# A change to a kernel

A Trainium2 kernel in Tile. Each change is traced through the code before it is run; then its result is given, and at the end why.

## The inputs

From the reference program:

~~~python
D_MODEL = 1024
BATCH = 1
SEQ = 256
DEPTH = 2
HEAD_DIM = 64
NSA_HEADS = 8
NSA_KV_GROUPS = 2
NSA_HPG = NSA_HEADS // NSA_KV_GROUPS
MOBA_HEADS = 8
CMP_STRIDE = 16
CMP_LEN = 2 * CMP_STRIDE
CMP_HIDDEN = 128
SEL_BLOCK = 64
SEL_TOPK = 16
WINDOW = 512
MOBA_BLOCK = 256
MOBA_TOPK = 3
Q_CHUNK = 128
ROPE_THETA = 10000.0
D_FF = -(-8 * D_MODEL // (3 * 256)) * 256
NEG = -1e30
FORCE_SCORE = 1e4
NSA_QW = NSA_HEADS * HEAD_DIM
NSA_KVW = NSA_KV_GROUPS * HEAD_DIM
NSA_GATEW = NSA_HEADS * 3
MOBA_W = MOBA_HEADS * HEAD_DIM
BRANCH_GATEW = 2 * D_MODEL
IN_SPLITS = (NSA_QW, NSA_KVW, NSA_KVW, NSA_KVW, NSA_KVW, NSA_KVW, NSA_KVW, NSA_GATEW, MOBA_W, MOBA_W, MOBA_W, BRANCH_GATEW)
IN_COLS = NSA_QW + 6 * NSA_KVW + NSA_GATEW + 3 * MOBA_W + BRANCH_GATEW
kernel_name = "nsa_moba_gated_hybrid_trunk"
_drawn_inputs = setup_inputs
def setup_inputs(seed: int = 0) -> dict:
    key = jax.random.key(seed)
    ks = jax.random.split(key, 24)
    def nrm(k, shape, s):
        return jax.random.normal(k, shape, jnp.float32) * s
    L, D, DH = DEPTH, D_MODEL, HEAD_DIM
    positions = (jnp.arange(SEQ, dtype=jnp.int32)[None, :] +
                 jax.random.randint(ks[2], (BATCH, 1), 0, 1024, dtype=jnp.int32)).astype(jnp.int32)
    return {
        "x": nrm(ks[0], (BATCH, SEQ, D), 1.0),
        "c": nrm(ks[1], (BATCH, D), 1.0),
        "positions": positions,
        "w_ada": nrm(ks[3], (L, D, 6 * D), 0.5 * D ** -0.5),
        "b_ada": nrm(ks[4], (L, 6 * D), 0.02),
        "norm_mix": 1.0 + nrm(ks[5], (L, D), 0.02),
        "norm_ffn": 1.0 + nrm(ks[6], (L, D), 0.02),
        "w_in": nrm(ks[7], (L, D, IN_COLS), D ** -0.5),
        "nsa_q_gain": 1.0 + nrm(ks[8], (L, DH), 0.02),
        "nsa_k_gain": 1.0 + nrm(ks[9], (L, DH), 0.02),
        "nsa_cmp_pe": nrm(ks[10], (L, CMP_LEN, DH), 0.1),
        "nsa_cmp_k_w1": nrm(ks[11], (L, CMP_LEN * DH, CMP_HIDDEN), (CMP_LEN * DH) ** -0.5),
        "nsa_cmp_k_w2": nrm(ks[12], (L, CMP_HIDDEN, DH), CMP_HIDDEN ** -0.5),
        "nsa_cmp_v_w1": nrm(ks[13], (L, CMP_LEN * DH, CMP_HIDDEN), (CMP_LEN * DH) ** -0.5),
        "nsa_cmp_v_w2": nrm(ks[14], (L, CMP_HIDDEN, DH), CMP_HIDDEN ** -0.5),
        "moba_q_gain": 1.0 + nrm(ks[15], (L, DH), 0.02),
        "moba_k_gain": 1.0 + nrm(ks[16], (L, DH), 0.02),
        "w_up_nsa": nrm(ks[17], (L, NSA_QW, D), NSA_QW ** -0.5),
        "w_up_moba": nrm(ks[18], (L, MOBA_W, D), MOBA_W ** -0.5),
        "w_out": nrm(ks[19], (L, D, D), D ** -0.5),
        "w_ffn_in": nrm(ks[20], (L, D, 2 * D_FF), D ** -0.5),
        "w_ffn_out": nrm(ks[21], (L, D_FF, D), D_FF ** -0.5),
    }
def setup_inputs(seed=0):
    import zlib
    import numpy as np
    out = dict(_drawn_inputs(seed))
    spreads = {}
    factors = {'norm_mix': 8.0,
     'norm_ffn': 6.443,
     'nsa_q_gain': 8.0,
     'nsa_k_gain': 8.0,
     'nsa_cmp_pe': 8.0,
     'moba_q_gain': 8.0,
     'moba_k_gain': 8.0}
    for name, (base, spread) in spreads.items():
        noise = np.random.default_rng([zlib.crc32(name.encode()), seed]).standard_normal(out[name].shape)
        drawn = base * np.exp(spread * noise) if base else spread * noise
        out[name] = __import__('jax').numpy.asarray(drawn.astype(out[name].dtype))
    for name, factor in factors.items():
        out[name] = (out[name] * factor).astype(out[name].dtype)
    return out
~~~

## The kernel

This version passes the check below. Parts that the changes do not touch are left out, as marked.

~~~python
from collections import deque
import concourse.bass as bass
import concourse.tile as tile
from concourse import mybir
from concourse.masks import make_identity
F32 = mybir.dt.float32
F32R = mybir.dt.float32r
BF16 = mybir.dt.bfloat16
I32 = mybir.dt.int32
AF = mybir.ActivationFunctionType
ALU = mybir.AluOpType
AX = mybir.AxisListType
# ... lines 13 to 71 left out
def AP(x):
    return x.ap() if isinstance(x, Ref) else x
def cols(x):
    n = 1
    for d in AP(x).shape[1:]:
        n *= d
    return n
class Op:
    def __init__(self, no, alts, key):
        self.no, self.alts, self.key = no, alts, key
        self.preds, self.succs, self.acc, self.new = {}, [], [], []
        self.bytes = 0
        self.level = 0.0
        self.stage, self.first, self.boost = None, False, 0.0
        self.func, self.loads = None, None
    def rank(self, e):
        return self.level + self.boost + (FIRST if self.first and e != "PE" else 0.0)
FIRST = 1000.0
LAT = {"PE": 0.24, "DVE": 0.09, "ACT": 0.09, "POOL": 0.2, "SP": 0.0, "Q": 0.0}
TABLES = ((AF.Exp, AF.Tanh), (AF.Sin,), (AF.Silu, AF.Sin, AF.Tanh), (AF.Ln, AF.Exp))
SIZE = {F32: 4, F32R: 4, BF16: 2, I32: 4}
# ... lines 93 to 100 stand in the diff
    def slots(self, kind, aps, cells=None, psum=False):
        self.kinds[kind] = Kind([Slot(a, cells[i] if cells else [Cell()]) for i, a in enumerate(aps)], psum)
    def val(self, kind, view=lambda a: a, dt=None, spare=False):
        k = self.kinds[kind]
        v = Val(k, view, kind, dt)
        v.spare = spare
        k.queue.append(v)
        self.allvals.append(v)
        return Ref(v, lambda a: a)
    def touch(self, op, ref, write):
        if not isinstance(ref, Ref):
            return
        v, part = ref.val, ref.part or ()
        if v.ops == 0:
            assert write, "read before it is written"
            op.new.append(v)
        keep = []
        for h in v.hist:
            o, p, w = h
            n = min(len(p), len(part))
            if p[:n] == part[:n] and (w or write) and o is not op:
                op.preds[o.no] = o
            if not (write and p[:len(part)] == part):
                keep.append(h)
        keep.append((op, part, write))
        v.hist = keep
        if v not in op.acc:
            op.acc.append(v)
            v.ops += 1
    def ahead(self, on=True):
        prog = self
        class Ahead:
            def __enter__(self):
                self.was, prog.first = prog.first, prog.first or on
            def __exit__(self, *a):
                prog.first = self.was
        return Ahead()
    def op(self, alts, reads, writes, nbytes=0):
# ... lines 139 to 141 left out
        else:
            op = Op(len(self.ops), alts, self.key)
            op.bytes, op.stage, op.first, op.boost = nbytes, self.stage, self.first, self.boost
            self.ops.append(op)
# ... lines 146 to 150 left out
    def burst(self):
        prog = self
        class Burst:
            def __enter__(self):
                prog.open = Op(len(prog.ops), {"PE": (0.0, [])}, prog.key)
                prog.ops.append(prog.open)
                prog.open.stage, prog.open.boost = prog.stage, prog.boost
# ... lines 158 to 160 left out
    def levels(self):
        for op in self.ops:
            for p in op.preds.values():
                p.succs.append(op)
        soft = {}
        for k in self.kinds.values():
            vs = list(k.queue)
            n = len(k.slots)
            for a, b in zip(vs, vs[n:]):
                if a.hist and b.hist:
                    last = max(h[0].no for h in a.hist)
                    first = b.first.no
                    if last < first:
                        soft.setdefault(last, []).append(self.ops[first])
        for op in reversed(self.ops):
            c = min(c for c, _ in op.alts.values()) + (op.bytes / 385e3 + 2.0 if op.bytes else 0.0)
            e = next(iter(op.alts))
# ... lines 178 to 180 left out
            for s in soft.get(op.no, ()):
                best = max(best, s.level)
            op.level = best + c + op.key
    def order(self):
# ... lines 185 to 194 left out
        free = {e: 0.0 for e in LAT}
        dma = 0.0
        ready = [op for op in self.ops if not npred[op.no]]
        out = []
        eps = {"PE": 0.08, "DVE": 0.05, "ACT": 0.05, "POOL": 0.05, "SP": 0.0, "Q": 0.0}
        ends = self.ended = {}
        table = ()
        def place(op):
# ... lines 203 to 207 left out
            for v in op.new:
                k = v.kind
                i = taken.get(id(k), 0)
# ... lines 211 to 227 left out
                picks.append(best[1])
            return t, picks
        loads = deque(op.no for op in self.ops if "SP" in op.alts)
        issued = set()
        left = len(self.ops)
        while left:
# ... lines 234 to 236 left out
            while loads and loads[0] in issued:
                loads.popleft()
            for op in ready:
                if "SP" in op.alts and op.no != loads[0] and self.ops[loads[0]].stage == "lead":
# ... lines 241 to 244 left out
                for e, (c, _) in op.alts.items():
                    est = max(free[e], pl[0],
                              max((f if q == e else f + LAT[q] for f, q in rt[op.no].values()), default=0.0))
                    per.setdefault(e, []).append((est, op, pl[1], c))
            self.done, self.ready = out, ready
            assert per, "stuck"
            for e, cs in per.items():
                t0 = min(c[0] for c in cs)
                if e == "SP":
                    pick = min(cs, key=lambda c: (max(c[0], free[e] + 0.3), c[1].no))
                else:
                    pick = max((c for c in cs if c[0] <= t0 + eps[e]), key=lambda c: (c[1].rank(e), -c[1].no))
                    if pick[3] > 1.0 and e != "PE":
                        soon = [c for c in cs if c[0] < t0 + self.WAIT * pick[3]
                                and c[1].rank(e) > pick[1].rank(e) + 5.0]
                        if soon:
                            pick = min(soon, key=lambda c: (c[0], -c[1].rank(e)))
                if best is None or pick[0] < best[0]:
                    best = (pick[0], e, pick[1], pick[2], pick[3])
            t, e, op, picks, c = best
            if len(op.alts) > 1:
                done = {x: next(y[0] for y in per[x] if y[1] is op) + op.alts[x][0] for x in op.alts}
                e = min(done, key=lambda x: done[x] + self.BIAS.get(x, 0.0))
                c = op.alts[e][0]
                t = done[e] - c
            for v, s in zip(op.new, picks):
                v.kind.queue.popleft()
                v.slot, v.placed = s, True
                for cell in s.cells:
                    cell.busy = True
            if e == "PE" and self.filler:
                f = self.fill(free[e], t)
# ... lines 277 to 282 stand in the diff
                table = next(x for x in TABLES if op.func in x)
                t = max(t, free[e] + 1.28)
            if op.bytes:
                free[e] = t + c
                if e == "SP":
                    dma = max(dma, t + c + 0.5) + op.bytes / 385e3
                    end = dma + 2.0
                else:
                    end = t + c + 6.5
            else:
                free[e] = t + c
                end = t + c
            ends[op.no] = end
            for v in op.acc:
                v.left -= 1
                v.end = max(v.end, end + LAT[e])
                if v.left == 0:
                    for cell in v.slot.cells:
                        cell.busy, cell.free_at = False, v.end
            ready.remove(op)
            if e == "SP":
                issued.add(op.no)
            for s in op.succs:
                npred[s.no] -= 1
                rt[s.no][op.no] = (end, e if not op.bytes else "SP")
                if not npred[s.no]:
                    ready.append(s)
            out.append((t, e, op))
        self.rt, self.ends = rt, ends
        self.span = max(ends.values())
        self.trace = [(t, e, op, op.alts[e][0]) for t, e, op in out]
        return out
    def fill(self, t0, t1):
        z = self.zeros.val
# ... lines 317 to 324 stand in the diff
        bank = self.filler[min(banks)[1]][1]
        zs = self.zeros
        op = Op(-1, {"PE": (n * cost, [lambda: self.nc.tensor.matmul(
            bank.rearrange("p (a b) -> p a b", b=P), AP(zs), AP(zs)[:, None, :].to_broadcast([P, 4, P]),
            start=True, stop=True)] * n)}, 0.0)
        op.stage = "fill"
        return t0, op
    def emit(self):
        for t, e, op in self.order():
            for v in op.new:
                v.settle()
            for f in op.alts[e][1]:
                f()
class Engines:
    def __init__(self, prog):
        self.p, self.nc = prog, prog.nc
    def raw(self, eng, cost, fn, reads, writes):
        self.p.op({eng: (cost, [fn])}, reads, writes)
    @staticmethod
    def _psum(*rs):
        return any(isinstance(r, Ref) and r.val.kind.psum for r in rs)
    def _vec(self, engs, n, two, fn, reads, writes, psum=False, extra=0.0):
        alts = {}
        for e in engs:
            if e == "DVE":
# ... lines 350 to 354 left out
    def tt(self, out, a, b, op, engs=("DVE",)):
        self._vec(engs, cols(out), True, lambda v: v.tensor_tensor(AP(out), AP(a), AP(b), op=op), [a, b], [out])
    def stt(self, out, a, s, b, op0, op1, accum=None):
        kw = {} if accum is None else {"accum_out": accum}
        n = cols(out)
        self._vec(("DVE",), n, True,
# ... lines 361 to 363 left out
    def ttr(self, out, a, b, op0, op1, init, accum):
        self._vec(("DVE",), cols(out), True,
                  lambda v: v.tensor_tensor_reduce(AP(out), AP(a), AP(b), 1.0, init, op0, op1, AP(accum)),
                  [a, b], [out, accum], extra=0.08)
    def ts(self, out, a, s1, s2, op0, op1=None, engs=("DVE",)):
# ... lines 369 to 372 left out
    def copy(self, out, a, engs=("DVE",)):
        self._vec(engs, cols(out), False, lambda v: v.tensor_copy(AP(out), AP(a)), [a], [out], psum=self._psum(a))
    def reduce(self, out, a, op, negate=False):
        kw = {"negate": True} if negate else {}
        self._vec(("DVE",), cols(a), True, lambda v: v.tensor_reduce(AP(out), AP(a), op=op, axis=AX.X, **kw),
                  [a], [out])
    def recip(self, out, a):
        self._vec(("DVE",), cols(out), True, lambda v: v.reciprocal(AP(out), AP(a)), [a], [out])
    def act(self, out, a, func, scale=None, bias=None, accum=None, late=()):
        kw, reads = {}, [a]
        c = (0.17 if self._psum(a) else 0.215) + cols(out) / 1200
        if scale is not None:
            kw["scale"] = scale
            reads.append(scale)
            c += 0.08 if isinstance(scale, Ref) else 0.0
        if bias is not None:
            kw["bias"] = bias
            reads.append(bias)
            c += 0.08
        writes = [out]
        if accum is not None:
            kw["accum_out"] = accum
            writes.append(accum)
            c += 0.2
        op = self.p.op({"ACT": (c, [lambda: self.nc.scalar.activation(AP(out), AP(a), func,
                                                                      **{k: AP(x) for k, x in kw.items()})])},
                       reads + list(late), writes)
        if any(func in x for x in TABLES):
            op.func = func
    def evac(self, out, a):
        n = cols(out)
        self.p.op({"ACT": (0.17 + n / 1200, [lambda: self.nc.scalar.activation(AP(out), AP(a), AF.Copy)]),
                   "DVE": (0.155 + n / 960, [lambda: self.nc.vector.tensor_copy(AP(out), AP(a))])}, [a], [out])
    def mm(self, out, lhsT, rhs, start, stop, cost=None):
        if cost is None:
            n = cols(rhs)
            full = str(AP(lhsT).dtype) == str(F32)
            cost = (4 * n / 2400 + 0.006) if full else n / 2400 + 0.0135
        self.p.op({"PE": (cost, [lambda: self.nc.tensor.matmul(AP(out), AP(lhsT), AP(rhs), start=start, stop=stop)])},
                  [lhsT, rhs], [out])
    def tr(self, out, a, ident):
        self.p.op({"PE": (0.109, [lambda: self.nc.tensor.transpose(AP(out), AP(a), AP(ident))])}, [a, ident], [out])
    def dma(self, out, src, q="SP", least=60000):
        o = AP(out)
        n = SIZE[o.dtype]
        for d in o.shape:
            n *= d
        eng = {"SP": self.nc.sync, "POOL": self.nc.gpsimd}[q]
        self.p.op({q: (0.07 if q == "SP" else 0.6, [lambda: eng.dma_start(AP(out), AP(src))])},
# ... lines 422 to 428 stand in the diff
BOOST = {"nsa": (40.0, 30.0), "moba": (10.0, 0.0)}
OUT_TURNS = [(0, 0, 0), (1, 0, 0), (0, 0, 1), (0, 1, 0), (1, 1, 0), (1, 0, 1), (0, 1, 1), (1, 1, 1)]
FFN_TURNS = [(c, k, t) for t in range(2) for c, k in ((0, 0), (1, 0), (0, 1), (1, 1))]
def trunk_kernel(tc, pools, A):
    nc = tc.nc
    cp, ps, dr = pools
    L = A["w_in"].shape[0]
    D = A["x"].shape[-1]
    S = A["x"].shape[-2]
    DH = 64
    NT = S // P
    KD = D // P
    DFF = A["w_ffn_out"].shape[1]
    KF = DFF // P
    x_in = A["x"].rearrange("b s d -> (b s) d")
    out = A["out"].rearrange("b s d -> (b s) d")
    R = Program(nc)
    E_ = Engines(R)
    tt, stt, ttr, ts, act, evac, mm, tr, dma = (E_.tt, E_.stt, E_.ttr, E_.ts, E_.act, E_.evac, E_.mm, E_.tr, E_.dma)
    def tiles(kind, n, shape, dt=F32):
        R.slots(kind, [cp.tile(list(shape), dt, name=f"{kind}{i}", tag=f"{kind}{i}") for i in range(n)])
# ... lines 450 to 454 left out
    R.filler = [(c[0], b) for c, b in zip(bc, banks)]
    for kind, ids in (("acc", (0, 1, 2)), ("s", (3, 4)), ("y", (5,)), ("t", (6, 7)), ("n", (0, 1, 2, 3, 4, 5))):
        R.slots(kind, [banks[i] for i in ids], [bc[i] for i in ids], psum=True)
# ... lines 458 to 463 left out
        R.kinds[kind] = Kind([Slot(first, [big[i]], fresh(i), i in spare) for i in ids], inturn=inturn)
# ... lines 465 to 499 left out
    NV = 2 * L * KD + L * 6 * KD + L * 16
    vecs = const("vecs", [P, NV + 3])
    rows = const("rows", [P, 32 + 256 * L])
    posi = vecs.of("pos")[:, NV:NV + 3].bitcast(I32)
    inv = rows.of("inv")[:, :32]
    gvec = [rows.of("g")[:, 32 + 256 * l:32 + 256 * (l + 1)] for l in range(L)]
    normT = vecs.of("norm")[:, :2 * L * KD].rearrange("p (a l k) -> p a l k", a=2, l=L)
    bT = vecs.of("b")[:, 2 * L * KD:8 * L * KD].rearrange("p (l s k) -> p l s k", l=L, s=6)
    peT = vecs.of("pe")[:, 8 * L * KD:NV].rearrange("p (l j) -> p l j", l=L)
# ... lines 509 to 519 left out
    def pool_memset(v, val, eng="POOL"):
        e = {"POOL": nc.gpsimd, "DVE": nc.vector}[eng]
        E_.raw(eng, 0.2, lambda: e.memset(AP(v), val), [], [v])
    ada, mods = {}, {}
    def ada_tiles(l):
        if l not in ada:
            r, mod = {}, {}
            for nm, kind in (("m", 0), ("f", 3)):
                v = const(f"mod_{nm}{l}", [P, 2, KD])
                mod[kind] = v
                r["sh_" + nm] = v[:, 0]
                r["A_" + nm] = v[:, 1]
            ada[l], mods[l] = r, mod
        return mods[l], ada[l]
    def ada_dot(w, col):
        stt(w, w, 0.5, crow, ALU.mult, ALU.mult, accum=col)
    def ada_mod(l, k0, ks, part=None):
        v = mods[l][k0].of(part)
        tt(v[:, :, ks], v[:, :, ks], bT[:, l, k0:k0 + 2, ks], ALU.add)
        tt(v[:, 1, ks], v[:, 1, ks], normT[:, k0 // 3, l, ks], ALU.mult)
    def ada_rows(l, kind, k, col):
        aw = R.val("aw")
        dma(aw, A["w_ada"][l, kind * D + k * P:kind * D + (k + 1) * P])
        ada_dot(aw, col)
    def ada_all():
        for l, nm in ((0, "g_m"), (0, "f"), (0, "g_f"), (1, "m"), (1, "g_m"), (1, "f"), (1, "g_f")):
            mod, _ = ada_tiles(l)
            if nm in ("m", "f"):
                kind = {"m": 0, "f": 3}[nm]
                for k in range(KD):
                    for j in range(2):
                        ada_rows(l, kind + j, k, mod[kind].of((j, k))[:, j, k:k + 1])
                        if (k, j) == (KD - 1, 1):
                            ada_mod(l, kind, slice(0, KD))
                        yield
                continue
            kind = {"g_m": 2, "g_f": 5}[nm]
            gcol = small(KD, "gcol", 2)
            for k in range(KD):
                ada_rows(l, kind, k, gcol.of(k)[:, k:k + 1])
                if k == KD - 1:
                    tt(gcol, gcol, bT[:, l, kind], ALU.add)
                    ada[l][nm + "_col"] = gcol
                yield
    ada_it = ada_all()
    ada_due = [0.0]
    def gate(l, nm):
        while nm + "_col" not in ada.get(l, {}):
            next(ada_it)
        gcol = ada[l][nm + "_col"]
        g = ada[l][nm] = R.val("gbc")[:, :D]
        for hf in range(2):
            bt = R.val("t")
            with R.burst():
                if hf == 0:
                    R.touch(R.open, g, True)
                for j in range(4):
                    c = 4 * hf + j
                    tr(bt[:, j * P:(j + 1) * P], gcol[:, c:c + 1].to_broadcast([P, P]), ident)
            evac(g.of(hf)[:, hf * 512:(hf + 1) * 512], bt)
    def ada_pace(n):
        ada_due[0] += n
        while ada_due[0] >= 1.0:
            ada_due[0] -= 1.0
            next(ada_it, None)
    PACE = [0.0]
    class Unit:
        whole = None
    def split_unit(raw, kt, n, spare=False):
        w = kt * n
# ... lines 590 to 592 left out
        with R.ahead():
            act(hi, raw, AF.Copy)
# ... lines 595 to 599 left out
    def load_unit(src, kt, n, whole=False, spare=False):
        raw = R.val("raw", spare=spare)
        dma(raw[:, :kt * n].rearrange("p (k n) -> p k n", k=kt), src.rearrange("(k p) n -> p k n", p=P))
# ... lines 603 to 620 left out
    def split_into(hi, lo, src, scale=None):
        if scale is None:
            act(hi, src, AF.Copy)
            tt(lo, src, hi.bitcast(F32), ALU.subtract)
        else:
            act(hi, src, AF.Copy, scale=scale)
            stt(lo, src, scale, hi.bitcast(F32), ALU.mult, ALU.subtract)
        return [(hi[:, j * P:(j + 1) * P], lo[:, j * P:(j + 1) * P]) for j in range(4)]
    def quarter(v, i, *path):
        for p_ in path:
            v = v.of(p_)
        return v[:, i * 512:(i + 1) * 512]
    def rstd_of(ss, n, mul, add, tag):
# ... lines 634 to 636 left out
        E_.raw("POOL", 1.1 + 0.13 * n, lambda: nc.gpsimd.tensor_tensor(AP(r), AP(r), AP(mh), op=ALU.pow), [r, mhalf], [r])
        return r
    def h_rstd(t, log):
# ... lines 640 to 642 left out
        for i in range(2):
            xi, si, xo = x[t].of(i)[:, i * 512:(i + 1) * 512], s2.of(i)[:, i:i + 1], xr[i]
            R.op({"ACT": (0.84, [(lambda o, a, b: lambda: nc.scalar.activation(AP(o), AP(a), AF.Square, accum_out=AP(b)))
                                 (xo, xi, si)]),
                  "DVE": (0.77, [(lambda o, a, b: lambda: nc.vector.scalar_tensor_tensor(
# ... lines 648 to 655 left out
        else:
            ts(r, s1, 1.0 / D, b, ALU.mult, ALU.add)
            E_.raw("POOL", 0.6, lambda: nc.gpsimd.tensor_tensor(AP(r), AP(r), AP(mhalf), op=ALU.pow), [r, mhalf], [r])
        return xr, r
    def log_soon(late):
        R.boost = 1000.0
        op = R.op({"ACT": (1.28, [lambda: nc.scalar.preload_act_table_set("natural_log_exp_and_others")])}, late, [])
        op.loads = TABLES[3]
        R.boost = 0.0
    def h_norm(t, log=True):
        xr, r = h_rstd(t, log)
        for i in range(2):
            xi, xo = x[t].of(i)[:, i * 512:(i + 1) * 512], xr[i]
            R.op({"ACT": (0.72, [(lambda o, a: lambda: nc.scalar.activation(AP(o), AP(a), AF.Copy, scale=AP(r)))(xo, xi)]),
                  "DVE": (0.45, [(lambda o, a: lambda: nc.vector.tensor_scalar(AP(o), AP(a), AP(r), None, op0=ALU.mult))
# ... lines 671 to 678 left out
    def h_chain(t, Am, SHm):
        with R.ahead():
            R.boost = HBOOST[t]
            r = h_chain_(t, Am, SHm)
            R.boost = 0.0
            return r
    def h_chain_(t, Am, SHm):
        R.stage = R.stage[:1] + "h"
# ... lines 687 to 689 left out
        for half in range(2):
# ... lines 691 to 693 left out
            hi, lo = quarter(hv_, 2 * half, half, 0), quarter(hv_, 2 * half + 1, half, 1)
            if half == 0 and t == 0:
                for k in range(4):
# ... lines 697 to 702 left out
                    res.append((u, v))
# ... lines 704 to 717 left out
    def rope_tables(l, gt):
        G = gt.rearrange("p (a d) -> p a d", d=DH)
        for t in range(3):
# ... lines 721 to 726 left out
            tt(ct[:np_].rearrange("p a (h d) -> p (a h) d", h=2), g8,
               sincos[:np_, 0, t, None, :].to_broadcast([np_, 2 * na, 32]), ALU.mult, engs=("POOL",))
            tt(st[:np_].rearrange("p a (h d) -> p a h d", h=2), gs,
               nsin[:np_, t, None, :, :].to_broadcast([np_, na, 2, 32]), ALU.mult, engs=("POOL",))
# ... lines 731 to 751 left out
    def consts():
        pool_memset(zb, 0.0, "DVE")
        E_.raw("POOL", 0.8, lambda: make_identity(nc, AP(ident)), [], [ident])
# ... lines 755 to 757 left out
        pool_memset(ones, 1.0, "DVE")
        pool_memset(mhalf, -0.5, "DVE")
    def masks():
# ... lines 761 to 765 left out
        E_.raw("POOL", 0.3, lambda: nc.gpsimd.iota(AP(ji), pattern=[[1, P]], base=0, channel_multiplier=-1), [], [ji])
        ts(maskf[:, P:], ji, 0.0, NEG, ALU.is_gt, ALU.mult)
        E_.raw("POOL", 0.6, lambda: nc.gpsimd.iota(AP(jc).rearrange("p (t h n) -> p t h n", t=NT, h=8),
# ... lines 769 to 772 left out
    def angles():
        tiles("posf", 1, [P, 3])
        posf = R.val("posf")
        E_.copy(posf, posi, engs=("POOL",))
        ang, kk, kt = (temp(96) for _ in range(3))
        a3 = ang.rearrange("p (a b) -> p a b", b=32)
        po = ("POOL",)
        tt(a3, posf[:, :, None].to_broadcast([P, 3, 32]), inv[:, None, :].to_broadcast([P, 3, 32]), ALU.mult, engs=po)
        MAGIC = 12582912.0
        ts(kk, ang, 1.0 / TWO_PI, 0.0, ALU.mult, ALU.add, engs=po)
        ts(kk, kk, MAGIC, 0.0, ALU.add, ALU.add, engs=po)
        ts(kk, kk, -MAGIC, 0.0, ALU.add, ALU.add, engs=po)
        for c in (C1, C2, C3, C4):
            ts(kt, kk, -c, 0.0, ALU.mult, ALU.add, engs=po)
            tt(ang, ang, kt, ALU.add, engs=po)
        PIF = 3.1415925
        ts(ang, ang, PIF, -PIF, ALU.min, ALU.max, engs=po)
        act(sincos[:, 1].rearrange("p a b -> p (a b)"), ang, AF.Sin)
        act(ang, ang, AF.Abs)
        ts(ang, ang, -1.0, TWO_PI / 4, ALU.mult, ALU.add, engs=po)
        act(sincos[:, 0].rearrange("p a b -> p (a b)"), ang, AF.Sin)
        ts(nsin[:, :, 0, :], sincos[:, 1], -1.0, 0.0, ALU.mult, ALU.add, engs=po)
        E_.copy(nsin[:, :, 1, :], sincos[:, 1], engs=po)
    COLS = [(512, 512), (1024, 280), (0, 512), (1304, 512)]
    NC0 = 1816
    def lead_in(bs, h, W):
        R.stage = "lead"
        cr = R.val("aw")[0:1]
        dma(cr, A["c"])
# ... lines 802 to 815 stand in the diff
            load(k)
        with R.ahead():
            consts()
        R.first = True
        for i in range(2):
            th = temp()
            ci = cr[:, i * 512:(i + 1) * 512]
            act(th[0:1], ci, AF.Tanh, scale=0.5)
            stt(th[0:1], th[0:1], 1.0, ci, ALU.add, ALU.mult)
            b = R.val("acc")
            mm(b, ones, th[0:1], True, True)
            act(crow.of(i)[:, i * 512:(i + 1) * 512], b, AF.Copy)
        xr = [h_norm(t, False) for t in range(NT)]
        xT = {}
        for q in range(4):
            b = R.val("s" if q < 2 else "t")
            with R.burst():
                for k in range(2):
                    for t in range(NT):
                        c0 = (q % 2) * 256 + k * P
                        tr(b[:, (k * NT + t) * P:(k * NT + t + 1) * P], xr[t][q // 2][:, c0:c0 + P], ident)
            xT[q] = R.val("pt" if q < 3 else "tmp")
            act(xT[q], b, AF.Copy)
        R.first = False
        for kind in (1, 4):
            ts(bT[:, :, kind], bT[:, :, kind], 1.0, None, ALU.add)
        R.key = 4.0
        angles()
        rope_tables(0, gvec[0])
        R.key = 0.0
# ... lines 846 to 850 left out
        for k in range(KD):
# ... lines 852 to 856 left out
            with R.ahead():
# ... lines 858 to 861 left out
                act(hi, d, AF.Copy)
                tt(lo, d, hi.bitcast(F32), ALU.subtract)
                for t in range(NT):
                    ts_ = slice(t * P, (t + 1) * P)
                    h[t].append((hi[:, ts_], lo[:, ts_], d[:, ts_]))
# ... lines 867 to 876 left out
    def sublayer_mix(l, h):
        W = A["w_in"][l]
# ... lines 879 to 881 left out
        ev, kv_, qv, vv, yv = (R.val(x_) for x_ in ("e", "kk", "qq", "ve", "yy"))
        E = [quarter(ev, i, i) for i in range(2)]
        kT3 = quarter(kv_, 0, "T").rearrange("p (b k) -> p b k", b=2)
        kb3 = [quarter(kv_, 1 + i, "b", i).rearrange("p (c k) -> p c k", c=2) for i in range(2)]
# ... lines 886 to 893 left out
        def post_grpA(t, b1, b2):
            R.stage = f"{l}postA"
            kvd = temp()
            act(kvd.rearrange("p (c u d) -> p c u d", u=2, d=DH),
                v3(b1[:, :256], DH)[:, :, None, :].to_broadcast([P, 4, 2, DH]), AF.Copy)
# ... lines 899 to 901 left out
            for br, src in ((0, b1[:, 256:384]), (1, b2[:, 0:128])):
                a, c = rope(src, 2, 1, t)
                tt(kk.of(br)[:, br * 128:(br + 1) * 128], a, c, ALU.add, engs=("DVE", "POOL"))
            v = R.val("vsw").rearrange("p (b c) -> p b c", b=2)
            act(v.of(0)[:, 0], b1[:, 384:512], AF.Copy)
            act(v.of(1)[:, 1], b2[:, 128:256], AF.Copy)
# ... lines 908 to 930 left out
        def post_qa(t, b):
            R.stage = f"{l}post"
# ... lines 933 to 936 left out
            tt(q.rearrange("p (c g d) -> p g c d", c=4, g=2), a.rearrange("p (g c d) -> p g c d", g=2, c=4),
               c.rearrange("p (g c d) -> p g c d", g=2, c=4), ALU.add, engs=("DVE", "POOL"))
            qaT[t] = heads_T(quarter(qv, t, t), q)
        def post_qb(t, b):
            R.stage = f"{l}post"
# ... lines 942 to 944 left out
            tt(a, a, c, ALU.add, engs=("DVE", "POOL"))
            qbT[t] = heads_T(quarter(qv, 2 + t, 2 + t), a)
        def post_kb(t, b):
            R.stage = f"{l}post"
            ss = sumsq([(b, 512)], 8, "ss8")
            a, c = rope(b, 8, 3, t)
            r = rstd_of(ss, 8, 1.0 / DH, EPS, "rkb")
            tt(a, a, c, ALU.add, engs=("DVE", "POOL"))
            tt(v3(a, DH), v3(a, DH), r[:, :, None].to_broadcast([P, 8, DH]), ALU.mult)
            bt = trans4(a)
            for i in range(2):
                evac(kb3[i].of(t)[:, :, t * P:(t + 1) * P], v3(bt[:, i * 256:(i + 1) * 256], P))
        def post_vb(t, b):
            R.stage = f"{l}post"
            v = quarter(vv, t, t)
            with R.ahead():
                evac(v, b)
            vb[t] = v
        tg, tgv = {}, {}
        def mk_gbr(c):
            if c < 2:
                tgv[c] = R.val("tg")
            def post(t, b):
                g = quarter(tgv[c % 2], c // 2 * 2 + t, c // 2, t)
                with R.ahead():
# ... lines 970 to 975 stand in the diff
            for kh in range(2):
                u = win(c0, n, kh)
                for t in range(NT):
                    if kh == 0:
                        bs[t] = R.val("acc")
                    part(bs[t], h[t], u, 4 * kh, kh == 0, kh == 1)
            for t in range(NT):
                post(t, bs[t])
        def mlp():
            R.stage = f"{l}mlp"
            w1, w2 = [], []
            for nm in "kv":
                raw = R.val("raw").rearrange("p (j h) -> p j h", h=128)
                dma(raw, A[f"nsa_cmp_{nm}_w1"][l].rearrange("(j p) h -> p j h", p=P))
                w1.append(raw)
                w = R.val("w2")
                dma(w, A[f"nsa_cmp_{nm}_w2"][l])
                w2.append(w)
            b = R.val("y")
            with R.burst():
                mm(b[:, :P], identb, zb, True, False)
                for i in range(8):
                    for kv in range(2):
                        for jh in range(2):
# ... lines 1000 to 1002 left out
                            mm(b[r0:r0 + 31, :P], Ej[:, m0:m0 + 31, i], w1[kv][:, jh * 8 + i], False, i == 7,
                               cost=0.07)
            s = R.val("at")[:, :P]
            act(s, b[:, :P], AF.Copy)
# ... lines 1007 to 1009 left out
            act(hx, o, AF.Copy)
# ... lines 1011 to 1026 left out
            E_.raw("POOL", 1.2, lambda: nc.gpsimd.tensor_tensor(AP(r)[:64], AP(r)[:64], AP(mhalf)[:64], op=ALU.pow),
# ... lines 1028 to 1033 left out
            for u in range(2):
                for g in range(2):
                    pr = slice(u * 64 + g * 32, u * 64 + g * 32 + 32)
                    act(vbd[u][pr, g * 64:(g + 1) * 64], b2[pr, 64:], AF.Copy)
            bt = R.val("t")
            tr(bt[:, :64], kbd_tok, ident[:64, :64])
            act(kbd, bt[:, :64], AF.Copy)
        prs = [slice(0, 64), slice(64, 128)]
        def softmax_T(s, t, nh, rq_small, cols_, gate):
# ... lines 1043 to 1061 left out
            alts = {"DVE": (0.69, [lambda: nc.vector.tensor_tensor(AP(p3), AP(p3), AP(rib), op=ALU.mult)])}
            alts["ACT"] = (nh * (0.295 + nk / 1200),
                           [(lambda i: lambda: nc.scalar.activation(AP(p3)[:, i], AP(p3)[:, i], AF.Copy,
                                                                    scale=AP(ri)[:, i:i + 1]))(i) for i in range(nh)])
            alts["POOL"] = (nh * (0.46 + nk * 1.0e-3),
# ... lines 1067 to 1075 left out
        def nsa_cmp(t):
# ... lines 1077 to 1088 left out
            nm = small(8, "nmc", 2)
            sc3 = v3(sc, 32)
            E_.reduce(nm, sc3, ALU.max, negate=True)
            tt(sc3, sc3, nm[:, :, None].to_broadcast([P, 8, 32]), ALU.add)
# ... lines 1093 to 1107 left out
        def nsa(t):
            R.stage = f"{l}nsa{t}"
# ... lines 1110 to 1118 left out
            for p0 in range(0, 4, npair):
                s = [R.val("s") for _ in range(2)]
                with R.burst():
                    for c in range(npair):
                        for g in range(2):
                            mm(s[g][:, c * 2 * nk:(c + 1) * 2 * nk], q[prs[g], p0 + c], kT3[prs[g], :, :nk], True, True,
                               cost=4 * nk / 2400 + 0.03)
# ... lines 1126 to 1138 left out
                with R.burst():
                    for i, (br, k) in enumerate(keys):
                        for g in range(2):
                            pr = prs[g]
                            pv = pts[g].rearrange("p (c b k n) -> p c b k n", c=npair, b=2, n=P)
                            mm(y[pr, p0 * P:(p0 + npair) * P], vsw[k][:, br, pr], pv[:, :, br, k], False, False,
                               cost=npair * 0.107 + 0.015)
# ... lines 1146 to 1150 left out
            yaT[t] = whole_piece(quarter(yv, t, t), y)
        def moba(t):
            R.stage = f"{l}moba{t}"
# ... lines 1154 to 1159 left out
            for p0 in range(0, 4, npair):
                s = [R.val("s") for _ in range(2)]
                with R.burst():
                    for i in range(npair):
                        for g in range(2):
                            mm(s[g][:, i * nk:(i + 1) * nk], q[prs[g], p0 + i], kb3[(p0 + i) // 2][prs[g], (p0 + i) % 2, :nk], True, True,
                               cost=2 * nk / 2400 + 0.03)
                pts = {}
                for g in range(2):
                    def rbc(nb, mx):
                        stt(nb, mx, -1.0, rqv[:, g, p0:p0 + npair], ALU.mult, ALU.mult)
                    cols_ = [rq[:, 2 * (p0 + i) + g:2 * (p0 + i) + g + 1] for i in range(npair)]
                    pts[g] = softmax_T(s[g], t, npair, rbc, cols_, None)
                if y is None:
                    y = R.val("y")
                with R.burst():
                    for p in range(p0, p0 + npair):
                        for k in range(t + 1):
                            for g in range(2):
                                hh = 2 * p + g
                                c = (p - p0) * (t + 1) + k
                                mm(y[prs[g], p * P:(p + 1) * P], vb[k][:, hh * 64:(hh + 1) * 64],
                                   pts[g][:, c * P:(c + 1) * P], k == 0, k == t, cost=0.12)
# ... lines 1183 to 1189 stand in the diff
            for t in range(NT):
                qb = quarter(ev, 2 + t, 2 + t)
                evac(qb, bs[(3, t)])
                bs[(3, t)] = qb
            for t in range(NT):
                post_grpA(t, bs[(0, t)], bs[(1, t)])
            for t in range(NT):
                post_qa(t, bs[(2, t)])
            for t in range(NT):
                post_qb(t, bs[(3, t)])
        else:
            rope_tables(l, gvec[l])
            R.stage = f"{l}grpA"
            b1, b2 = {}, {}
            us = [(c0, n, bb, kh, win(c0, n, kh, True)) for c0, n, bb in ((512, 512, b1), (1024, 280, b2))
                  for kh in range(2)]
            for t in range(NT):
                for c0, n, bb, kh, u in us:
                    if kh == 0:
                        bb[t] = R.val("n")
# ... lines 1210 to 1221 stand in the diff
        for t in range(NT):
            moba(t)
        for c in range(4):
            if c == 2:
                PACE[0] = ADA_PACE[l][1]
            dense(2840 + c * 512, 512, mk_gbr(c))
        mT = [[], []]
        mv = [R.val("mT", dt=F32R) for _ in range(NT)]
        R.stage = f"{l}ups"
        for c in range(2):
            cs_ = slice(c * 512, (c + 1) * 512)
            bs = {}
            for w, ys in (("w_up_nsa", yaT), ("w_up_moba", ybT)):
                u = load_unit(A[w][l][:, cs_], 4, 512, True)
                for t in range(NT):
                    b = bs[(w, t)] = R.val("acc")
                    part(b, ys[t], u, 0, True, True)
            for t in range(NT):
                m1, m2 = temp(), temp()
                stt(m1, tg[(c, t)], 1.0, bs[("w_up_nsa", t)], ALU.add, ALU.mult)
                stt(m2, tg[(2 + c, t)], 1.0, bs[("w_up_moba", t)], ALU.add, ALU.mult)
                tt(m1, m1, m2, ALU.add, engs=("DVE", "POOL"))
                mT[t] += split_into(quarter(mv[t], 2 * c, c, 0), quarter(mv[t], 2 * c + 1, c, 1), trans4(m1), 0.5)
        WO = A["w_out"][l]
        R.stage = f"{l}wout"
        gate(l, "g_m")
        hf = [None, None]
        us = {}
        bs = {(c, t): R.val("n") for t in range(NT) for c in range(2)}
        for kh in range(2):
            for c in range(2):
                us[(c, kh)] = load_unit(WO[kh * 512:(kh + 1) * 512, c * 512:(c + 1) * 512], 4, 512, spare=True)
        log_soon([yv, *tgv.values()])
        for c, kh, t in OUT_TURNS:
            part(bs[(c, t)], mT[t], us[(c, kh)], 4 * kh, kh == 0, kh == 1)
        for t in range(NT):
            for c in range(2):
                resid(l, t, c, bs[(c, t)], ada[l]["g_m"])
            hf[t] = h_chain(t, ada[l]["A_f"], ada[l]["sh_f"])
        return hf
    def resid(l, t, c, b, g):
        cs_ = slice(c * 512, (c + 1) * 512)
        r = temp()
        R.boost = HBOOST[t] if l < L - 1 or g is ada[l]["g_m"] else 0.0
        with R.ahead():
            tt(r, b, g[:, cs_], ALU.mult)
            xx = x[t].of(c)[:, cs_]
            tt(xx, xx, r, ALU.add)
        R.boost = 0.0
    def sublayer_ffn(l, h):
        W = A["w_ffn_in"][l]
        R.stage = f"{l}ffn"
        aT = {t: [] for t in range(NT)}
        last = [None]
        def post(t, n, bg, bu):
            th = temp(n)
            act(th, bg[:, :n], AF.Silu)
            tt(th, th, bu[:, :n], ALU.mult)
            bt = R.val("t")
            with R.burst():
                for k in range(n // P):
                    tr(bt[:, k * P:(k + 1) * P], th[:, k * P:(k + 1) * P], ident)
            if t == 0:
                last[0] = R.val("aT", dt=F32R)
            hi, lo = (quarter(last[0], 2 * t + i, t, i)[:, :n] for i in range(2))
            act(hi, bt[:, :n], AF.Copy)
            tt(lo, bt[:, :n], hi.bitcast(F32), ALU.subtract)
            aT[t] += [(hi[:, j * P:(j + 1) * P], lo[:, j * P:(j + 1) * P]) for j in range(n // P)]
        PACE[0] = ADA_PACE[l][2]
        c0 = 0
        while c0 < DFF:
# ... lines 1293 to 1308 left out
            for t in range(NT):
                post(t, n, b["g", t], b["u", t])
            c0 += n
        WO = A["w_ffn_out"][l]
        R.stage = f"{l}fout"
# ... lines 1314 to 1317 left out
        for i in range(nu):
            ada_pace(PACE[0])
            raw = R.val("raw")
            dma(raw.rearrange("p (k n) -> p k n", k=2), WO[i * 256:(i + 1) * 256].rearrange("(k p) n -> p k n", p=P))
            us.append(split_unit(raw, 2, D, l < L - 1 and i >= nu - 4))
        nl = 3 if l == L - 1 else 4
        keys = [(i, t, k, c) for i in range(nu - nl) for t in range(NT) for k in range(2) for c in range(2)]
        if l == L - 1:
            keys += [(i, t, k, c) for t in range(NT) for c in range(2) for i in range(nu - nl, nu) for k in range(2)]
        else:
            keys += [(i, t, k, c) for t in range(NT) for i in range(nu - nl, nu) for k in range(2) for c in range(2)]
        for i, t, k, c in keys:
            kk = 2 * i + k
            cs_ = slice(c * 512, (c + 1) * 512)
            mm3(bs[(t, c)], aT[t][kk], us[i].hi[:, k, cs_], us[i].lo[:, k, cs_], kk == 0, kk == KF - 1)
        hn = []
        if l < L - 1:
            log_soon(last)
        for t in range(NT):
            for c in range(2):
                resid(l, t, c, bs[(t, c)], ada[l]["g_f"])
                if l == L - 1:
                    dma(out[t * P:(t + 1) * P, c * 512:(c + 1) * 512], x[t].of(c)[:, c * 512:(c + 1) * 512])
            if l < L - 1:
                hn.append(h_chain(t, ada[l + 1]["A_m"], ada[l + 1]["sh_m"]))
        return hn
    h = [[], []]
    for l in range(L):
        h = sublayer_mix(l, h)
        h = sublayer_ffn(l, h)
    with tc.manual_schedule():
        R.emit()
    return R
_INS = ["x", "c", "w_in",
        "nsa_cmp_k_w1", "nsa_cmp_k_w2", "nsa_cmp_v_w1", "nsa_cmp_v_w2",
        "w_up_moba", "w_out", "w_ffn_in", "w_ffn_out"]
def kernel(**inputs):
    import numpy as np
    import concourse.bacc as bacc
    from concourse.bass_utils import run_bass_kernel_spmd
    nc = bacc.Bacc("TRN2", target_bir_lowering=False, num_devices=1)
    host = {name: np.asarray(inputs[name]) for name in _INS}
    L, D = inputs["norm_mix"].shape
    def turned(a):
        return np.asarray(a).reshape(-1, P).T
    host["w_ada"] = np.asarray(inputs["w_ada"]).transpose(0, 2, 1)
    wn = np.asarray(inputs["w_up_nsa"])
    host["w_up_nsa"] = wn.reshape(L, 2, 4, 64, D).transpose(0, 2, 1, 3, 4).reshape(L, 512, D)
    host["vecs"] = np.concatenate([turned(inputs[n]) for n in ("norm_mix", "norm_ffn", "b_ada", "nsa_cmp_pe")], axis=1)
    pos = np.asarray(inputs["positions"]).reshape(-1)
    spots = np.zeros((P, 3), pos.dtype)
    spots[:, :2] = pos.reshape(2, P).T
    for g in range(2):
        spots[g * 32:g * 32 + 15, 2] = pos[31::16]
# ... lines 1372 to 1374 left out
    host["vecs"] = np.concatenate([host["vecs"], spots.view(np.float32)], axis=1)
# ... lines 1376 to 1389 left out
~~~

## The check

Each version is built for the chip and then run in the instruction-level simulator with its race detector on. The run must end, and the outputs must be finite and agree with the reference within bounds. A version can fail by a data race, a semaphore race, a deadlock, NaN or inf, wrong values, a read of memory that it has not written, or a refusal by the build. The simulator fills memory that was never written with NaN and refuses most reads of bytes that still belong to an earlier tile. Tile gives a tile its slot at its first write; tiles of one tag take their slots in the order in which the code first writes them, while other ready work may be reordered; a deadlock over slots is found when the kernel is built. The race detector takes semaphore waits and drains, with what follows from them, as order. Queue order serves between TensorE's matmuls and transposes, except in the row-tile case below; on another engine it does not order a compute instruction's write after an earlier compute instruction's read, whatever the distance. It also counts as data races, when nothing orders them, two engines on one PSUM bank and 32-partition quadrant, reads included; two matmuls from different row tiles of one tiling mode into one bank and quadrant; and two Pool instructions in which different Q7 cores both read or both write the same 16 partitions, the cores being counted from each operand's start partition. A wait on an engine's compute instruction covers its earlier compute instructions. Most reads of SBUF or PSUM bytes last written under another tensor's name are refused, padding included.

## Change 1, to the kernel above

~~~diff
--- before.py
+++ after.py
@@ -93,8 +93,9 @@
 class Program:
     WAIT = 1.0
     FILL, IDLE, ZERO = 1.4, 1.0, 0.23
+    FIRST_ZERO = (0.43, 11)
     filler, zeros = None, None
-    BIAS = {"DVE": 0.8, "POOL": 0.5}
+    BIAS = {"DVE": 0.6, "POOL": 0.5}
     def __init__(self, nc):
         self.nc, self.ops, self.kinds, self.key, self.open, self.allvals = nc, [], {}, 0.0, None, []
         self.stage, self.first, self.boost = "", False, 0.0
@@ -277,6 +278,7 @@
                 if f is not None:
                     out.append((f[0], e, f[1]))
                     free[e] = f[0] + f[1].alts[e][0]
+                    t = max(t, free[e])
             if op.loads is not None:
                 table = op.loads
             if e == "ACT" and op.func is not None and op.func not in table:
@@ -317,8 +319,9 @@
         if not z.placed or not z.hist or z.first.no not in self.ended:
             return None
         t0 = max(t0, self.ended[z.first.no] + LAT["DVE"])
-        cost = self.ZERO if t0 > 3.0 else 2 * self.ZERO
-        n = int((t1 - t0 - self.IDLE) / cost)
+        cost, n = self.ZERO, int((t1 - t0 - self.IDLE) / self.ZERO)
+        if t0 < 3.0:
+            cost, n = self.FIRST_ZERO
         banks = [(c.free_at, i) for i, (c, _) in enumerate(self.filler) if not c.busy]
         if t1 - t0 < self.FILL or n < 1 or not banks:
             return None
@@ -422,7 +425,9 @@
                   [src], [out], nbytes=max(n, least))
 WHOLE = (0, 2, 4, 6)
 WHOLE_UNITS = {(0, c, 1) for c in (2328, 2840, 3352)}
-ADA_PACE = [(0.4, 2.5, 1.0), (0.4, 1.2, 0.6)]
+SPILL = [("kb",), ("kb",)]
+SPILL_FIRST = True
+ADA_PACE = [(0.4, 2.5, 0.5), (0.0, 1.2, 0.6)]
 LEAD_KEY = 3.0
 HBOOST = (20.0, 20.0)
 HALF_BOOST = 20.0
@@ -802,14 +807,14 @@
         for t in range(NT):
             dma(x[t], x_in[t * P:(t + 1) * P])
         adas, raws = {}, {}
-        def load(k, between=lambda: None):
+        def load(k):
             adas[k] = R.val("sa")
             src = A["w_ada"][0, :2 * D].rearrange("(j k p) c -> p j k c", j=2, p=P)[:, :, k]
             dma(adas[k].rearrange("p (j c) -> p j c", j=2), src)
-            between()
             raws[k] = R.val("raw", lambda a: a[:, :NC0])
             dma(raws[k], W[k * P:(k + 1) * P, :NC0])
-        load(0, lambda: dma(vecs, A["vecs"], least=400000))
+        dma(vecs, A["vecs"], q="POOL")
+        load(0)
         load(1)
         dma(rows, A["rows"], least=400000)
         for k in range(2, KD):
@@ -970,6 +975,15 @@
                     act(g, b, AF.Tanh, scale=0.5)
                 tg[(c, t)] = g
             return post
+        def spilled(post, spots):
+            def go(t, b):
+                v, i = spots[t]
+                q = quarter(v, i, i)
+                R.stage = f"{l}post"
+                with R.ahead(SPILL_FIRST):
+                    act(q, b, AF.Copy)
+                post(t, q)
+            return go
         def dense(c0, n, post):
             R.stage = f"{l}d{c0}"
             bs = {}
@@ -1183,7 +1197,7 @@
             R.key = BOOST["moba"][t]
             ybT[t] = whole_piece(quarter(yv, 2 + t, 2 + t), y)
             R.key = 0.0
-        cA = [(512, 512), (1024, 280), (0, 512)]
+        SP = {"qa": [(kv_, 3), (ev, 2)], "qb": [(ev, 2), (ev, 3)], "kb": [(vv, 2), (vv, 3)]}
         if l == 0:
             bs = {}
             lead_in(bs, h, W)
@@ -1210,12 +1224,12 @@
                     part(bb[t], h[t], u, 4 * kh, kh == 0, kh == 1)
             for t in range(NT):
                 post_grpA(t, b1[t], b2[t])
-            dense(0, 512, post_qa)
+            dense(0, 512, spilled(post_qa, SP["qa"]) if "qa" in SPILL[l] else post_qa)
         PACE[0] = ADA_PACE[l][0]
         mlp()
         if l:
-            dense(1304, 512, post_qb)
-        dense(1816, 512, post_kb)
+            dense(1304, 512, spilled(post_qb, SP["qb"]) if "qb" in SPILL[l] else post_qb)
+        dense(1816, 512, spilled(post_kb, SP["kb"]) if "kb" in SPILL[l] else post_kb)
         dense(2328, 512, post_vb)
         for t in range(NT):
             nsa(t)
~~~

### Trace

1. The hunks, in order.
- H1: adds `FIRST_ZERO = (0.43, 11)`; `BIAS["DVE"]` goes from 0.8 to 0.6, which affects the engine pick for ops with alternatives.
- H2: `t = max(t, free[e])` after a filler; modelled time only.
- H3: `fill` issues 11 zero matmuls when `t0 < 3.0`; touches a PSUM bank from `self.filler` and `zeros`.
- H4: adds `SPILL`, `SPILL_FIRST`; `ADA_PACE` goes from 1.0 to 0.5 at [0][2] and from 0.4 to 0.0 at [1][0].
- H5: the `vecs` load moves from SP to `q="POOL"`, ahead of `load(0)`.
- H6: adds `spilled`, an ACT copy from an "acc" bank into a quarter of an SBUF value.
- H7: `cA` is removed and `SP` is added, naming quarters of `kv_`, `ev`, `vv`.
- H8: the `dense` calls select `spilled` for names in `SPILL[l]`.

2. H2, H3. Does the filler write a bank that holds live data? `banks = [... if not c.busy]` picks only banks whose cell is free. A cell is freed when `v.left == 0`, so every accessor is already earlier in `out`. `fill` is called after `cell.busy = True` is set for the picked op's new values, so that op's bank is excluded. Each matmul is `start=True, stop=True`, [128, 4×128] = 512 fp32, one bank. The write goes to the same Tile tensor as the earlier readers, so Tile sees it and orders it. With n = 11 the test `n < 1` is false, and `t1 - t0 < self.FILL` still guards. 11 × 0.43 = 4.73 may overrun `t1`, and H2 then pushes `t` back. Only modelled times move. `zeros` is read only after `z.first.no in self.ended`.

3. H1. Ops with alternatives (`evac`, `tt` with `("DVE", "POOL")`) may change engine. `evac` offers only ACT and DVE, so no PSUM read reaches Pool through it. Could ACT and DVE meet on one bank? In `post_kb` two `evac`s read halves of `bt`. Both read one Tile tensor, and Tile serializes two engines on one bank of a tensor. A new order still respects `op.preds`, and slots are released only at `v.left == 0`. `assert per, "stuck"` could fire under a new order; `place` is partly left out, and nothing printed forces it.

4. H5. `dma` maps "POOL" to `nc.gpsimd`, with dtype F32 on both sides and no transpose. The Trainium skill, DMA: Bandwidth & Descriptors, allows plain copies from GpSimd. NV = 32 + 96 + 32 = 160, so the shape is [128, 163], 652 bytes per partition, contiguous. `op.bytes = max(83456, 60000)` is non-zero, so `end = t + c + 6.5`. `loads` holds only "SP" ops, so the lead ordering no longer includes this load. The write has the empty part, so the readers `vecs.of("pos")`, `"norm"`, `"b"`, `"pe"` all match `p[:0] == part[:0]` and depend on it. The `pos` columns hold int32 bits viewed as F32; small integers are subnormals, not NaN, and a same-dtype copy moves bytes. The load is still the first write of `vecs`.

5. H4, pacing. Can a modulation be read before `ada_all` has emitted its writes? The stream yields 8 (0,g_m), 16 (0,f), 8 (0,g_f), 16 (1,m), 8, 16, 8, for totals 8, 24, 32, 48, 56, 72, 80. Deadlines: 24 by `h_chain(t, ada[0]["A_f"], ...)`, 48 by the end of `sublayer_ffn(0)`, 72 by `h_chain` in mix of layer 1. `gate` forces only up to its own `_col`.
- `load_unit` is partly left out; the count below takes one `ada_pace(PACE[0])` per unit, as `fout` shows for its own loop.
- Layer 0 mix: `PACE = 0.4` covers `dense(1816)`, `dense(2328)` and gbr c = 0, 1: 8 units, 3.2. Then 2.5 covers gbr c = 2, 3 (4 units), ups (4), and wout (4): 30. The total is about 33 ≥ 24. This part is unchanged by the diff.
- Layer 0 ffn: DFF = 2816, 6 chunks (5 × 512 + 256), g and u, two K halves: about 24 units; `nu` = 11. 35 × 0.5 = 17.5, total about 50.7 ≥ 48. The margin is under three steps. With whole-K units for the last chunk the count is 33, giving 49.7, still ≥ 48.
- Layer 1 group A and `dense(0)` run before `PACE[0] = ADA_PACE[1][0]`, so at 0.5: 6 units, 3.0, total about 53.7. Then 0.0 for 10 units. Then 1.2 × 8 = 9.6 before `gate(1, "g_m")`, total 63.3 ≥ 56, so the gate forces nothing. Four wout units add 4.8: about 68.1 against the deadline of 72.
- That is short by about four. The lines of `win` and `load_unit` are left out, so the calls per unit are not shown. The same count under the old constants gives 33 + 35 = 68, +6 = 74, so the old code had slack under any count, and gives no calibration.

6. Correction of step 5. The ffn loop's unit split (lines 1293 to 1308) is left out, and so is whether the `mlp` or `win` paths pace separately. If a shortfall existed, the form follows from the printed lines: `ada_tiles(1)` has made `mod_f1`, earlier k columns are written, so `v.ops != 0` and the assert in `touch` stays silent. `h_chain` would then read columns not yet written and without `ada_mod`. Four missing steps means k = 6, 7 of [P, 2, KD]. The count rests on unseen lines, including any forcing in lines 1314 to 1317 or 687 to 689, so it stays a possible fault, not a certain one.

7. H6 to H8. Only "kb" is active: spots `(vv, 2)`, `(vv, 3)`. `quarter(vv, i, i)` is columns 1024:1536 and 1536:2048, parts (2,), (3,). `post_vb` uses `quarter(vv, t, t)` for t = 0, 1, columns 0:1024, so they are disjoint. The view of kind "ve" is left out; sibling values `ev`, `qv`, `yv` from the same line are addressed to quarter 3. The first write of `vv` is now `act(q, b, AF.Copy)` at t = 0, a write, so `touch` registers it as new. All 512 columns are written before `sumsq` and `rope` read `q`. ACT reading PSUM and writing SBUF is legal. `vv` takes its slot one dense earlier. `k.queue` order within kind "ve" is one value per layer. The kind's previous value ends in `moba` of layer 0, well before layer 1's `dense(1816)`. `rope` on an SBUF source already occurs for `qb` via `quarter(ev, 2 + t, 2 + t)`, starting at partition 0 as `q` does.

8. H7. `cA` has no printed use left, and `COLS` carries the same tuples.

9. Weighing. The spill, the Pool load and the filler each close on printed lines. The pacing cut is the open risk: at one pace call per unit, layer 1 reaches about 68 of 72 before `h_chain` reads `A_f`. The printed constants together with `ada_pace(PACE[0])` per raw load in `fout` point to that shortfall. The layer 0 deadline is met only narrowly under the same count. The first effect would be a read of columns of `mod_f1` never written. Forecast: a read of unwritten memory, with a pass the next most likely outcome.

Verdict before the run: it reads memory that it has not written, or goes out of bounds (chance of passing: 45 in 100).

### Result

The version read memory that it had not written, or went out of bounds.

~~~text
RuntimeError: Attempt to read data for sbuf tensor mod_f10_198 (id: 132) accessed memory that's uninitialized
~~~

## Trying a fix

Step 5 found it: `mod_f10` is slot 0 of `mod_f1`, so layer 1's `A_f`/`sh_f` are read before `ada_all` finishes. A repair must advance `ada_it` until `ada_mod` ends. The same guard before layer 1's `A_m` covers that narrow deadline; `ADA_PACE` stays.

~~~diff
--- before.py
+++ after.py
@@ -557,4 +557,5 @@
                         if (k, j) == (KD - 1, 1):
                             ada_mod(l, kind, slice(0, KD))
+                            ada[l][nm + "_done"] = True
                         yield
                 continue
@@ -583,4 +584,7 @@
                     tr(bt[:, j * P:(j + 1) * P], gcol[:, c:c + 1].to_broadcast([P, P]), ident)
             evac(g.of(hf)[:, hf * 512:(hf + 1) * 512], bt)
+    def ada_need(l, nm):
+        while nm + "_done" not in ada.get(l, {}):
+            next(ada_it)
     def ada_pace(n):
         ada_due[0] += n
@@ -1269,4 +1273,5 @@
         for c, kh, t in OUT_TURNS:
             part(bs[(c, t)], mT[t], us[(c, kh)], 4 * kh, kh == 0, kh == 1)
+        ada_need(l, "f")
         for t in range(NT):
             for c in range(2):
@@ -1348,4 +1353,5 @@
         if l < L - 1:
             log_soon(last)
+            ada_need(l + 1, "m")
         for t in range(NT):
             for c in range(2):
~~~

Every column write and the closing `ada_mod` now precede `h_chain` in program order, so `touch` records them as predecessors whatever the unit count. By step 5's count about four rows are forced, each with one `aw` value and one dot, and no new tile. The forced rows alter the schedule, and a fault later in layer 1 may have been hidden. A pass is likely. Chance of passing: 84 in 100.

The patched version passed the check.

The run confirms that forcing block `(1, "f")` before `h_chain` ends the read; the patched version was not run on a chip. The patch cures the fault and keeps `ADA_PACE` and the spills. It gives up even pacing where the stream lags, as the remaining rows come together. The "must" of the try is too strict: the kernel before the change passes with its old `ADA_PACE` and no guard. That `mod_f10` is slot 0 of `mod_f1` is only likely, since `const` is left out, as is the figure of four rows. No run tested the `(l + 1, "m")` guard alone.

## Why change 1 failed

The deciding rule comes from the code: `touch` orders an op only after accesses already traced, and asserts only when `v.ops == 0`. Once part of a value is written, a read traced before the writer of another part passes silently. `gate` forces the stream only up to its own `_col`, and block `(1, "g_m")` comes before `(1, "f")` in it, so before the change nothing but the pace in `ADA_PACE` protected `A_f` and `sh_f`.

By the code, a chip would be harmed too: it would read stale SBUF bytes, and the written columns without `ada_mod`'s bias and norm (not run).

The trace in hindsight. Step 5 decided the forecast: its totals 33.2 (given as about 33), 50.7, 53.7, 63.3 and 68.1 against 72 add up from its figure of about 24 units in the ffn loop, and step 6 gave the right form, with the silent assert. Step 5 rested on a guess, one `ada_pace` call per unit in left-out lines; its "slack under any count" was tested for one count only, and step 7 inferred the width of `vv` from sibling values, so step 9 says too much where it has the spill close on printed lines. Steps 1 and 2 leave out that `order` picks by the modelled times, so H2 can also move the emitted order. The first result settles step 6's doubt: nothing left out completes the `(1, "f")` block before `mod_f1` is read. Neither run confirms a shortfall of exactly four steps. The spill, Pool load and filler stand unchanged in the patched version, which passes the check with them.

To carry over. When a change can make a generator of producer ops lag behind its consumers, count its steps up to each consumer, and check whether that consumer forces the generator or only trusts the pace.
